# A change to a kernel

A Trainium2 kernel in Tile for eight cores. Each change is traced through the code before it is run; then its result is given, and at the end why.

## The inputs

From the reference program:

~~~python
D_MODEL = 1024
BATCH = 1
SEQ = 256
DEPTH = 1
N_HEADS = 8
HEAD_DIM = 128
ATTN_WIDTH = N_HEADS * HEAD_DIM
CONV_WIDTH = 1024
CONV_K = 3
MOBA_BLOCK = 256
MOBA_TOPK = 3
Q_CHUNK = 8
N_BUCKETS = 32
MAX_DISTANCE = 128
EPS = 1e-6
IN_WIDTHS = (ATTN_WIDTH, ATTN_WIDTH, ATTN_WIDTH, ATTN_WIDTH,
             CONV_WIDTH, CONV_WIDTH, CONV_WIDTH, CONV_WIDTH,
             D_MODEL, D_MODEL)
IN_COLS = sum(IN_WIDTHS)
IN_OFFSETS = tuple(int(o) for o in np.cumsum(IN_WIDTHS)[:-1])
kernel_name = "moba_shortconv_gated_hybrid_layer"
_drawn_inputs = setup_float32
def setup_float32(seed: int = 0) -> dict:
    key = jax.random.key(0)
    ks = jax.random.split(key, 13)
    nrm = jax.random.normal
    f32 = jnp.float32
    return {
        "x": nrm(ks[0], (BATCH, SEQ, D_MODEL), f32),
        "c": nrm(ks[1], (BATCH, D_MODEL), f32),
        "norm_g": 1.0 + 0.05 * nrm(ks[2], (DEPTH, D_MODEL), f32),
        "w_ada": 0.5 * D_MODEL ** -0.5 * nrm(ks[3], (DEPTH, D_MODEL, 3 * D_MODEL), f32),
        "b_ada": 0.1 * nrm(ks[4], (DEPTH, 3 * D_MODEL), f32),
        "w_in": D_MODEL ** -0.5 * nrm(ks[5], (DEPTH, D_MODEL, IN_COLS), f32),
        "conv_w": CONV_K ** -0.5 * nrm(ks[6], (DEPTH, CONV_K, CONV_WIDTH), f32),
        "w_o_attn": ATTN_WIDTH ** -0.5 * nrm(ks[7], (DEPTH, ATTN_WIDTH, D_MODEL), f32),
        "w_o_conv": CONV_WIDTH ** -0.5 * nrm(ks[8], (DEPTH, CONV_WIDTH, D_MODEL), f32),
        "w_out": D_MODEL ** -0.5 * nrm(ks[9], (DEPTH, D_MODEL, D_MODEL), f32),
        "rel_bias": 0.5 * nrm(ks[10], (N_BUCKETS, N_HEADS), f32),
        "final_g": 1.0 + 0.05 * nrm(ks[11], (D_MODEL,), f32),
    }
def setup_float32(seed=0):
    import zlib
    import numpy as np
    out = dict(_drawn_inputs(seed))
    spreads = {}
    factors = {'norm_g': 3.329, 'rel_bias': 4.818}
    for name, (base, spread) in spreads.items():
        noise = np.random.default_rng([zlib.crc32(name.encode()), seed]).standard_normal(out[name].shape)
        drawn = base * np.exp(spread * noise) if base else spread * noise
        out[name] = __import__('jax').numpy.asarray(drawn.astype(out[name].dtype))
    for name, factor in factors.items():
        out[name] = (out[name] * factor).astype(out[name].dtype)
    return out
def setup_inputs():
    return {k: jnp.asarray(v).astype(jnp.bfloat16) for k, v in setup_float32(0).items()}
~~~

## The kernel

This version passes the check below.

~~~python
import math
from contextlib import ExitStack
import ml_dtypes
import numpy as np
from concourse import bass, mybir
BF = mybir.dt.bfloat16
F32 = mybir.dt.float32
ALU = mybir.AluOpType
ACT = mybir.ActivationFunctionType
AX = mybir.AxisListType
MESH = ("core_a", "core_b", "hbm")
PAIR = ("core_a", "core_b")
MASK = -1.0e30
XK = ((0, 2), (2, 4), (4, 8))
CHUNKS = ((0, 128), (128, 64), (192, 64))
def input_shard_spec():
    return {
        "x": (None, MESH, None),
        "c": (None, MESH),
        "w_ada": (None, MESH, None),
        "conv_w": (None, None, PAIR),
        "w_o_attn": (None, PAIR, None),
        "w_o_conv": (None, PAIR, None),
        "w_out": (None, None, MESH),
        "rel_bias": (None, PAIR),
        "final_g": (MESH,),
    }
def _buckets(n):
    n = np.asarray(n)
    nf = np.maximum(n, 1).astype(np.float32)
    large = 16 + (np.log(nf / np.float32(16)) / np.float32(math.log(8.0)) * np.float32(16)).astype(np.int32)
    return np.where(n < 16, n, np.minimum(large, 31))
def _bucket_table():
    t = np.zeros((2, 33, 384), np.float32)
    for j in range(256):
        t[0, int(_buckets(255 - j)), j] = 1.0
    t[0, 32, 256:] = MASK
    t[1, 32, :] = MASK
    t[1, 32, 255] = 0.0
    return t.reshape(66, 384).astype(ml_dtypes.bfloat16)
def _role_table():
    t = np.zeros((2, 128, 4), np.float32)
    t[0, :, 0:3] = (1.0, 0.0, 128 ** -0.5)
    t[1, :, 0:3] = (0.0, 1.0, 1.0)
    return t.reshape(256, 4)
def _after(tc, later, earlier, why):
    tc.add_manual_dep(
        later.ins,
        earlier.ins.name,
        mybir.DependencyInfo(mybir.DependencyClass.Sync, mybir.DependencyReason.DATA),
        reason=why,
    )
def kernel(tc, ins, outs):
    nc = tc.nc
    out = outs[0]
    V, S, G, T, SY = nc.vector, nc.scalar, nc.gpsimd, nc.tensor, nc.sync
    x, c, norm_g, w_ada, b_ada, w_in = (ins[k] for k in ("x", "c", "norm_g", "w_ada", "b_ada", "w_in"))
    conv_w, w_oa, w_oc, w_out = (ins[k] for k in ("conv_w", "w_o_attn", "w_o_conv", "w_out"))
    rel_bias, final_g = ins["rel_bias"], ins["final_g"]
    oh_d = nc.inline_tensor(_bucket_table(), name="oh_tab")
    role_d = nc.inline_tensor(_role_table(), name="role_tab")
    groups = [list(range(8))]
    with (
        tc.sbuf_pool(name="sb", bufs=1) as sb,
        tc.psum_pool(name="ps", bufs=1) as ps,
    ):
        def bank(shape, dt, name):
            return ps.tile(shape, dt, name=name, tag="bank", bufs=8)
        def tile(shape, dt, name):
            return sb.tile(shape, dt, name=name)
        modp = tile([128, 16], F32, "modp")
        mod_all = tile([128, 8, 16], F32, "mod_all")
        gatep = tile([128, 8], F32, "gatep")
        gate_all = tile([128, 8, 8], F32, "gate_all")
        g_own = [tile([128, 2, 128], BF, f"g_own{t}") for t in range(2)]
        yp = [tile([128, 8, 128], BF, f"yp{t}") for t in range(2)]
        y_all = [tile([128, 8, 128], BF, f"y_all{t}") for t in range(2)]
        m_own = [tile([128, n], BF, f"m_own{i}") for i, (_, n) in enumerate(CHUNKS)]
        m_all = [tile([128, 8, 128], BF, f"m_all{t}") for t in range(2)]
        z_own = [tile([128, 128 // (t + 1)], BF, f"z_own{i}") for i, t in enumerate((0, 1, 1))]
        z_all = [tile([128, 8, 128], BF, f"z_all{t}") for t in range(2)]
        sq = [tile([128, t + 1], F32, f"sq{t}") for t in range(2)]
        sq_all = [tile([128, 8, t + 1], F32, f"sq_all{t}") for t in range(2)]
        xs = [tile([128, 32 * (b - a)], BF, f"xs{i}") for i, (a, b) in enumerate(XK)]
        xa = [tile([128, 8, 32 * (b - a)], BF, f"xa{i}") for i, (a, b) in enumerate(XK)]
        x32 = tile([32, 8, 128], BF, "x32")
        xo = tile([32, 8, 128], BF, "xo")
        shared = [t[:] for t in (mod_all, gate_all, *xa, xo, *y_all, *m_all, *z_all, *sq_all)]
        with tc.manual_schedule():
            S.preload_act_table_set("natural_log_exp_and_others")
            pida = S.partition_id()
            oh = tile([33, 384], BF, "oh")
            S.dma_start(out=oh[:], in_=oh_d[bass.ds((pida & 1) * 33, 33), :])
            warm = tile([128, 512], BF, "warm")
            V.memset(warm[:], 0.0)
            brow = tile([128, 128], BF, "brow")
            V.memset(brow[:], 0.0)
            rel = tile([33, 2], BF, "rel")
            V.memset(rel[:], 1.0)
            ngr = tile([8, 128], BF, "ngr")
            S.dma_start(out=ngr[:], in_=norm_g[0].rearrange("(k p) -> k p", p=128))
            S.dma_start(out=rel[0:32, :], in_=rel_bias[:, :])
            role = tile([128, 4], F32, "role")
            ones = tile([128, 224], BF, "ones")
            V.memset(ones[:], 1.0)
            wada = tile([128, 3072], BF, "wada")
            x16 = tile([128, 256], BF, "x16")
            SY.dma_start(out=x16[:], in_=x[0].rearrange("r (q f) -> (r q) f", q=4))
            for a, b in ((0, 512), (512, 2048)):
                SY.dma_start(out=wada[:, a:b], in_=w_ada[0][:, a:b])
            ccol = tile([128, 1], BF, "ccol")
            G.dma_start(out=ccol[:], in_=c[0].unsqueeze(1))
            G.dma_start(out=brow[0:16, :], in_=b_ada[0][0:2048].rearrange("(k p) -> k p", p=128))
            stack = ExitStack()
            cc = stack.enter_context(tc.collective(replica_groups=groups, shared_outs=shared, sems=11))
            ident = tile([128, 128], BF, "ident")
            G.affine_select(
                out=ident[:], in_=ones[:, 0:128], pattern=[[-1, 128]], compare_op=ALU.is_equal, fill=0.0,
                base=0, channel_multiplier=1,
            )
            blk = tile([128, 32], F32, "blk")
            G.affine_select(
                out=blk[:], in_=ones[:, 0:32], pattern=[[-4, 32]], compare_op=ALU.is_ge, fill=0.0,
                base=0, channel_multiplier=1,
            )
            G.affine_select(
                out=blk[:], in_=blk[:], pattern=[[4, 32]], compare_op=ALU.is_ge, fill=0.0,
                base=3, channel_multiplier=-1,
            )
            qrow = tile([128, 128], BF, "qrow")
            V.memset(qrow[:], 0.25)
            bg = tile([128, 128], BF, "bg")
            V.memset(bg[:], 0.0)
            eps = tile([128, 1], F32, "eps")
            V.memset(eps[:], 1e-6)
            def send(i, dst, src):
                cc.remote_dma_broadcast_einops(dst[:], src[:], remote_sem=cc.sems[i], repeat="R p f -> S p R f")
            def recv(i, dst):
                cc.wait_inc(cc.sems[i], 16, acquire=[dst[:]])
            pid = SY.partition_id()
            w_v = w_in[0].rearrange("(k p) n -> p k n", p=128)
            w4 = [tile([128, 8, 256], BF, f"w4_{i}") for i in range(4)]
            def load4(i, ks=slice(0, 8)):
                par = pid & 1
                off = (par * 5120, par * 5120 + 1024, par * 2048 + 2048, par * 4096 + 3072)[i]
                return SY.dma_start(out=w4[i][:, ks, :], in_=w_v[:, ks, bass.ds(off + (pid >> 1) * 256, 256)])
            load4(0)
            junk = tile([128, 512], BF, "junk")
            ms = tile([128, 1], F32, "ms")
            V.tensor_tensor_reduce(
                out=junk[:, 0:256], in0=x16[:], in1=x16[:], scale=1.0 / 1024.0, scalar=0.25e-6,
                op0=ALU.mult, op1=ALU.add, accum_out=ms[:],
            )
            pwarm = bank([128, 512], F32, "pwarm")
            def spin(n, p=pwarm):
                T.matmul(p[:, 0:n], lhsT=warm[:, 0:128], rhs=warm[:, 0:n], start=True, stop=True)
            for _ in range(5):
                spin(512)
            px = bank([128, 2, 128], BF, "px")
            for j in range(2):
                T.transpose(px[:, j, :], x16[:, j * 128 : (j + 1) * 128], ident[:])
            spin(128)
            pss = bank([128, 32], F32, "pss")
            T.matmul(pss[:], lhsT=ms[:].to_broadcast([128, 128]), rhs=blk[:], start=True, stop=True)
            e = tile([128, 1], F32, "e")
            S.activation(e[:], ccol[:], ACT.Exp, scale=-1.0)
            var = tile([128, 32], F32, "var")
            S.activation(var[:], pss[:], ACT.Ln)
            rs = tile([128, 32], F32, "rs")
            S.activation(rs[:], var[:], ACT.Exp, scale=-0.5)
            S.dma_start(out=role[:], in_=role_d[bass.ds((pida & 1) * 128, 128), :])
            S.preload_act_table_set("exp_and_others")
            sc = tile([128, 1], BF, "sc")
            V.tensor_scalar(out=e[:], in0=e[:], scalar1=1.0, scalar2=None, op0=ALU.add)
            V.reciprocal(e[:], e[:])
            V.tensor_tensor(out=sc[:], in0=ccol[:], in1=e[:], op=ALU.mult)
            pm = bank([128, 16], F32, "pm")
            id8 = tile([128, 16], BF, "id8")
            V.tensor_scalar(out=id8[:], in0=ident[:, 0:16], scalar1=0.125, scalar2=None, op0=ALU.mult)
            spin(512)
            def cols(lo, hi):
                for b in range(lo, hi):
                    T.matmul(
                        pm[:, b : b + 1], lhsT=wada[:, b * 128 : (b + 1) * 128], rhs=sc[:], start=(b == 0), stop=False
                    )
            cols(0, 4)
            cols(4, 16)
            T.matmul(pm[:], lhsT=brow[:], rhs=id8[:], start=False, stop=True)
            for i, (a, b) in enumerate(XK):
                if i == 2:
                    i_mod = V.tensor_copy(out=modp[:], in_=pm[:])
                q = (b - a) // 2
                V.tensor_tensor(
                    out=xs[i][:].rearrange("p (q c r) -> p q c r", q=q, c=2),
                    in0=px[:].rearrange("p c (r q) -> p q c r", q=4)[:, a // 2 : b // 2],
                    in1=rs[:].unsqueeze(1).unsqueeze(1).to_broadcast([128, q, 2, 32]), op=ALU.mult,
                )
            send(0, mod_all, modp)
            recv(0, mod_all)
            for i in range(3):
                send(8 + i, xa[i], xs[i])
                recv(8 + i, xa[i])
            sel = tile([32, 224], BF, "sel")
            G.affine_select(
                out=sel[:], in_=ones[0:32, :], pattern=[[-1, 224]], compare_op=ALU.is_equal, fill=0.0,
                base=96, channel_multiplier=1,
            )
            u = [tile([128, 258], BF, f"u{h}") for h in range(2)]
            for h in range(2):
                G.memset(u[h][:, 0:2], 0.0)
            png = bank([128, 8], BF, "png")
            spin(512)
            spin(128)
            T.transpose(png[:], ngr[:], ident[0:8, 0:8])
            erow = tile([2, 384], BF, "erow")
            _after(tc, load4(1, slice(0, 4)), i_mod, "keep the first exchanges ahead of the weight stream")
            load4(1, slice(4, 8))
            load4(3, slice(0, 4))
            toep = tile([128, 2, 256], BF, "toep")
            pe2 = bank([2, 384], F32, "pe2")
            T.matmul(pe2[:], lhsT=rel[:], rhs=oh[:], start=True, stop=True)
            S.copy(erow[:], pe2[:])
            for _ in range(3):
                spin(512)
            ng = tile([128, 8], F32, "ng")
            V.tensor_copy(out=ng[:], in_=png[:])
            mods = tile([128, 16], F32, "mods")
            V.tensor_reduce(out=mods[:], in_=mod_all[:].rearrange("p r b -> p b r"), axis=AX.X, op=ALU.add)
            gs = tile([128, 8], F32, "gs")
            V.scalar_tensor_tensor(out=gs[:], in0=mods[:, 8:16], scalar=1.0, in1=ng[:], op0=ALU.add, op1=ALU.mult)
            hT = [tile([128, 256], BF, f"hT{k}") for k in range(8)]
            def modulate(k):
                i = min(k // 2, 2)
                a = (k - XK[i][0]) * 32
                src = xa[i][:, :, a : a + 32]
                dst = hT[k][:].rearrange("p (R r) -> p R r", r=32)
                if k % 4 != 1:
                    V.tensor_scalar(
                        out=dst, in0=src, scalar1=gs[:, k : k + 1], scalar2=mods[:, k : k + 1], op0=ALU.mult, op1=ALU.add
                    )
                else:
                    S.activation(dst, src, ACT.Identity, scale=gs[:, k : k + 1], bias=mods[:, k : k + 1])
            for k in range(8):
                modulate(k)
            pidv = V.partition_id()
            def proj(i, h, p=None, ks=range(8)):
                p = p or bank([128, 256], F32, f"pj{i}{h}")
                for k in ks:
                    T.matmul(
                        p[:], lhsT=w4[i][:, k, h * 128 : (h + 1) * 128], rhs=hT[k][:], start=(k == 0), stop=(k == 7)
                    )
                return p
            qT = [tile([128, 256], BF, f"qT{h}") for h in range(2)]
            kT = [tile([128, 256], BF, f"kT{h}") for h in range(2)]
            y0 = tile([128, 256], BF, "y0")
            pq = [bank([128, 256], F32, f"pq{h}") for h in range(2)]
            for k in range(8):
                for h in range(2):
                    proj(0, h, pq[h], (k,))
            for h in range(2):
                er = erow[h : h + 1, :]
                SY.dma_start(
                    out=toep[:, h, :], in_=bass.AP(er.tensor, er.offset + 127, [list(er.ap[0]), [-1, 128], [1, 256]])
                )
            rt = tile([128, 6], BF, "rt")
            SY.dma_start(out=rt[:].rearrange("p (j h) -> p j h", h=2), in_=conv_w[0].rearrange("j (h p) -> p j h", p=128))
            load4(3, slice(4, 8))
            load4(2)
            wo = tile([128, 2, 1024], BF, "wo")
            with tc.If((pid & 1) == 0) as cmp:
                SY.dma_start(out=wo[:], in_=w_oa[0].rearrange("(h p) n -> p h n", p=128))
            with cmp.Else():
                SY.dma_start(out=wo[:], in_=w_oc[0].rearrange("(h p) n -> p h n", p=128))
            SY.dma_start(out=wada[:, 2048:3072], in_=w_ada[0][:, 2048:3072])
            SY.dma_start(out=x32[:], in_=x[0].rearrange("r (S f) -> r S f", f=128))
            SY.dma_start(out=bg[0:1, :], in_=b_ada[:, bass.ds(pid * 128 + 2048, 128)])
            wm = [tile([128, 8, 128], BF, f"wm{i}") for i in range(2)]
            for i in range(2):
                SY.dma_start(out=wm[i][:], in_=w_v[:, :, bass.ds(pid * 128 + 8192 + i * 1024, 128)])
            wout = tile([128, 8, 128], BF, "wout")
            wout_v = w_out[0].rearrange("(k p) n -> p k n", p=128)
            for h in range(2):
                S.activation(qT[h][:], pq[h][:], ACT.Copy, scale=role[:, 2:3])
            taps = tile([128, 6], F32, "taps")
            y1 = tile([128, 256], BF, "y1")
            pk = [bank([128, 256], F32, f"pk{h}") for h in range(2)]
            for h in range(2):
                proj(1, h, pk[h], range(0, 4))
            for h in range(2):
                p = proj(1, h, pk[h], range(4, 8))
                V.tensor_copy(out=kT[h][:], in_=p[:])
            V.tensor_tensor(out=u[0][:, 2:258], in0=qT[0][:], in1=kT[0][:], op=ALU.mult)
            V.tensor_scalar(out=taps[:], in0=rt[:, 0:6], scalar1=role[:, 1:2], scalar2=None, op0=ALU.mult)
            G.tensor_scalar(
                out=y0[:], in0=u[0][:, 2:258], scalar1=taps[:, 4:5], scalar2=role[:, 0:1], op0=ALU.mult, op1=ALU.add
            )
            def tap(j):
                V.scalar_tensor_tensor(
                    out=y0[:], in0=u[0][:, j : j + 256], scalar=taps[:, 2 * j : 2 * j + 1], in1=y0[:],
                    op0=ALU.mult, op1=ALU.add,
                )
            pg = [bank([128, 256], F32, f"pg{h}") for h in range(2)]
            proj(3, 0, pg[0], range(0, 4))
            nmax = [tile([128, 1], F32, f"nmax{j}") for j in range(4)]
            ssum = [tile([128, 2], F32, f"ssum{h}") for h in range(2)]
            dp = tile([128, 4, 128], BF, "dp")
            pp = [tile([128, 384], BF, f"pp{h}") for h in range(2)]
            lg = [tile([128, 384], F32, f"lg{h}") for h in range(2)]
            seg = ((0, 128), (128, 384))
            for h in range(2):
                for t in range(2):
                    a, b = seg[t]
                    w = b - a
                    j = 2 * h + t
                    pl = bank([128, 256], F32, f"pl{j}")
                    T.matmul(pl[:, 0:w], lhsT=qT[h][:, t * 128 : (t + 1) * 128], rhs=kT[h][:, 0:w], start=True, stop=True)
                    V.tensor_tensor_reduce(
                        out=lg[h][:, a:b], in0=pl[:, 0:w], in1=toep[:, h, 256 - w : 256], scale=-1.0, scalar=3.0e38,
                        op0=ALU.add, op1=ALU.min, accum_out=nmax[j][:],
                    )
                    if j == 0:
                        V.tensor_tensor(out=u[1][:, 2:258], in0=qT[1][:], in1=kT[1][:], op=ALU.mult)
                    S.activation(
                        pp[h][:, a:b], lg[h][:, a:b], ACT.Exp, scale=-1.0, bias=nmax[j][:], accum_out=ssum[h][:, t : t + 1]
                    )
            proj(3, 0, pg[0], range(4, 8))
            proj(3, 1, pg[1])
            S.activation(y1[:], u[1][:, 2:258], ACT.Identity, scale=taps[:, 5:6], bias=role[:, 0:1])
            cv = [tile([128, 256], F32, f"cv{j}") for j in range(2)]
            for j in range(2):
                G.tensor_tensor(
                    out=cv[j][:], in0=u[1][:, j : j + 256], in1=taps[:, 2 * j + 1 : 2 * j + 2].to_broadcast([128, 256]),
                    op=ALU.mult,
                )
            G.tensor_tensor(out=cv[0][:], in0=cv[0][:], in1=cv[1][:], op=ALU.add)
            G.tensor_tensor(out=y1[:], in0=y1[:], in1=cv[0][:], op=ALU.add)
            tap(1)
            def norm(h):
                V.reciprocal(ssum[h][:], ssum[h][:])
                for t in range(2):
                    V.tensor_scalar(
                        out=dp[:, 2 * h + t, :], in0=ident[:], scalar1=ssum[h][:, t : t + 1], scalar2=None, op0=ALU.mult
                    )
            tg = [tile([128, 256], BF, f"tg{h}") for h in range(2)]
            sg = tile([128, 2, 256], BF, "sg")
            norm(0)
            for h in range(2):
                S.activation(tg[h][:], pg[h][:], ACT.Tanh, scale=0.5)
            norm(1)
            tap(0)
            for h in range(2):
                V.scalar_tensor_tensor(out=sg[:, h, :], in0=tg[h][:], scalar=1.0, in1=pg[h][:], op0=ALU.add, op1=ALU.mult)
            for h, y in enumerate((y0, y1)):
                V.tensor_tensor(out=sg[:, h, :], in0=sg[:, h, :], in1=y[:], op=ALU.mult)
            vv = [tile([128, 256], BF, f"vv{t}") for t in range(2)]
            pv = [bank([128, 256], F32, f"pv{t}") for t in range(2)]
            def values(t, ks=range(8)):
                for k in ks:
                    T.matmul(
                        pv[t][:], lhsT=hT[k][:, t * 128 : (t + 1) * 128], rhs=w4[2][:, k, :], start=(k == 0), stop=(k == 7)
                    )
                if 7 in ks:
                    S.copy(vv[t][:], pv[t][:])
            pT = [tile([128, 2, 128 * (t + 1)], BF, f"pT{t}") for t in range(2)]
            def weights(t):
                pt = bank([128, 2, 128 * (t + 1)], F32, f"pt{t}")
                for h in range(2):
                    for i in range(t + 1):
                        T.matmul(
                            pt[:, h, i * 128 : (i + 1) * 128], lhsT=pp[h][:, (t + i) * 128 : (t + i + 1) * 128],
                            rhs=dp[:, 2 * h + t, :], start=True, stop=True,
                        )
                S.copy(pT[t][:], pt[:])
            def mix(t):
                p = bank([128, 2, 128], F32, f"pa{t}")
                for h in range(2):
                    for i in range(t + 1):
                        T.matmul(
                            p[:, h, :], lhsT=vv[i][:, h * 128 : (h + 1) * 128], rhs=pT[t][:, h, i * 128 : (i + 1) * 128],
                            start=(i == 0), stop=(i == t),
                        )
                V.tensor_tensor(out=g_own[t][:], in0=p[:], in1=sg[:, :, t * 128 : (t + 1) * 128], op=ALU.mult)
            def project(t):
                for b in range(0, 8, 2):
                    if (t, b) == (0, 4):
                        mix(1)
                    p = bank([128, 2, 128], F32, f"yb{b}{t}")
                    for i in range(2):
                        for h in range(2):
                            T.matmul(
                                p[:, i, :], lhsT=wo[:, h, (b + i) * 128 : (b + i + 1) * 128], rhs=g_own[t][:, h, :],
                                start=(h == 0), stop=(h == 1),
                            )
                    if b % 4 == 0:
                        V.tensor_copy(out=yp[t][:, b : b + 2, :], in_=p[:])
                    else:
                        last = S.copy(yp[t][:, b : b + 2, :], p[:])
                cc.remote_dma_broadcast_einops(
                    y_all[t][:], yp[t][:], remote_sem=cc.sems[2 + t], rearrange="R p S f -> S p R f"
                )
                recv(2 + t, y_all[t])
                return last
            pmm = {}
            tm = [tile([128, 2, 128], BF, f"tm{t}") for t in range(2)]
            def mproj(t, i, ks=range(8)):
                if 0 in ks:
                    pmm[t, i] = bank([128, 128], F32, f"pmm{t}{i}")
                for k in ks:
                    T.matmul(
                        pmm[t, i][:], lhsT=wm[i][:, k, :], rhs=hT[k][:, t * 128 : (t + 1) * 128],
                        start=(k == 0), stop=(k == 7),
                    )
            def gate(t, i):
                return S.activation(tm[t][:, i, :], pmm[t, i][:], ACT.Tanh, scale=0.5)
            values(0)
            weights(0)
            weights(1)
            values(1, range(0, 4))
            mix(0)
            values(1, range(4, 8))
            pgt = bank([128, 8], F32, "pgt")
            for b in range(8):
                o = 2048 + b * 128
                T.matmul(pgt[:, b : b + 1], lhsT=wada[:, o : o + 128], rhs=sc[:], start=True, stop=True)
            V.tensor_scalar(out=gatep[:], in0=pgt[:], scalar1=0.25, scalar2=None, op0=ALU.mult)
            cc.remote_dma_broadcast_einops(xo[:], x32[:], remote_sem=cc.sems[1], rearrange="R p S f -> S p R f")
            send(1, gate_all, gatep)
            cc.wait_inc(cc.sems[1], 32, acquire=[gate_all[:], xo[:]])
            i_y0 = project(0)
            _after(
                tc, SY.dma_start(out=wout[:, 0:4, :], in_=wout_v[:, 0:4, :]), i_y0, "let the first exchange go ahead"
            )
            mproj(0, 0)
            gate(0, 0)
            gcol = tile([128, 1], BF, "gcol")
            with nc.allow_low_precision("column operand of a matmul"):
                V.tensor_reduce(
                    out=gcol[:], in_=gate_all[:].rearrange("p r b -> p b r")[:, bass.ds(pidv, 1), :], axis=AX.X, op=ALU.add
                )
            i_y1 = project(1)
            _after(
                tc, SY.dma_start(out=wout[:, 4:8, :], in_=wout_v[:, 4:8, :]), i_y1, "let the second exchange go ahead"
            )
            fg = tile([128, 128], BF, "fg")
            SY.dma_start(out=fg[:], in_=final_g[:].unsqueeze(0).to_broadcast([128, 128]))
            pgb = bank([128, 128], F32, "pgb")
            T.matmul(pgb[:], lhsT=gcol[:].to_broadcast([128, 128]), rhs=ident[:], start=True, stop=False)
            T.matmul(pgb[:], lhsT=qrow[:], rhs=bg[:], start=False, stop=True)
            gb = tile([128, 128], BF, "gb")
            S.copy(gb[:], pgb[:])
            mproj(0, 1)
            gate(0, 1)
            wog = tile([128, 8, 128], BF, "wog")
            ys = tile([128, 4, 128], BF, "ys")
            def gated(ks):
                V.tensor_tensor(
                    out=wog[:, ks, :], in0=wout[:, ks, :], in1=gb[:].unsqueeze(1).to_broadcast([128, 4, 128]), op=ALU.mult
                )
            mms = [tile([128, 2, n], BF, f"mm{i}") for i, (_, n) in enumerate(CHUNKS)]
            def merge(c):
                lo, n = CHUNKS[c]
                t, q = lo // 128, slice(lo % 128, lo % 128 + n)
                py = bank([128, 2, n], F32, f"py{c}")
                src, m = (ys, 2) if c == 0 else (y_all[1], 4)
                for o in range(2):
                    for j in range(m):
                        T.matmul(
                            py[:, o, :], lhsT=ident[:], rhs=src[:, 2 * j + o, q], start=(j == 0), stop=(j == m - 1)
                        )
                V.scalar_tensor_tensor(
                    out=mms[c][:], in0=tm[t][:, :, q], scalar=1.0, in1=py[:], op0=ALU.add, op1=ALU.mult
                )
            def merged(c):
                lo, n = CHUNKS[c]
                t, q = lo // 128, slice(lo % 128, lo % 128 + n)
                V.tensor_tensor(out=m_own[c][:], in0=mms[c][:, 0, :], in1=mms[c][:, 1, :], op=ALU.add)
                cc.remote_dma_broadcast_einops(
                    m_all[t][:, :, q], m_own[c][:], remote_sem=cc.sems[4 + t], repeat="R p f -> S p R f"
                )
            V.tensor_tensor(out=ys[:], in0=y_all[0][:, 0:4, :], in1=y_all[0][:, 4:8, :], op=ALU.add)
            mproj(1, 0, range(0, 4))
            merge(0)
            mproj(1, 0, range(4, 8))
            gate(1, 0)
            merged(0)
            gated(slice(0, 4))
            recv(4, m_all[0])
            mproj(1, 1)
            i_tm = gate(1, 1)
            _after(tc, S.preload_act_table_set("natural_log_exp_and_others"), i_tm, "table for the final norm")
            merge(1)
            merge(2)
            merged(1)
            merged(2)
            gated(slice(4, 8))
            cc.wait_inc(cc.sems[5], 32, acquire=[m_all[1][:]])
            ZC = ((0, 0, 128), (1, 0, 64), (1, 64, 64))
            pz = [bank([128, n], F32, f"pz{c}") for c, (_, _, n) in enumerate(ZC)]
            for c, (t, o, n) in enumerate(ZC):
                for i in range(4):
                    T.matmul(
                        pz[c][:], lhsT=sel[:, 96 - 32 * i : 224 - 32 * i], rhs=xo[:, 4 * t + i, o : o + n],
                        start=(i == 0), stop=False,
                    )
            pw = bank([128, 512], F32, "pw")
            spin(512, pw)
            for c, (t, o, n) in enumerate(ZC):
                p = pz[c]
                for k in range(8):
                    T.matmul(p[:], lhsT=m_all[t][:, k, :], rhs=wog[:, k, o : o + n], start=False, stop=(k == 7))
                V.tensor_tensor(out=z_own[c][:], in0=p[:], in1=fg[:, o : o + n], op=ALU.mult)
                cc.remote_dma_broadcast_einops(
                    z_all[t][:, :, o : o + n], z_own[c][:], remote_sem=cc.sems[6 + t], repeat="R p f -> S p R f"
                )
                i = o // 64
                S.activation(junk[:, 0:n], p[:], ACT.Square, scale=1.0 / 32.0, accum_out=sq[t][:, i : i + 1])
                if c != 1:
                    send(6 + t, sq_all[t], sq[t])
                    cc.wait_inc(cc.sems[6 + t], (2 + t) * 16, acquire=[z_all[t][:], sq_all[t][:]])
            out_v = out[0].rearrange("(t p) (r f) -> p t r f", p=128, f=128)
            fs = [tile([128, 1], F32, f"fs{t}") for t in range(2)]
            ob = [tile([128, 8, 128], BF, f"ob{t}") for t in range(2)]
            def total(t):
                V.tensor_reduce(out=fs[t][:], in_=sq_all[t][:].rearrange("p r i -> p (r i)"), axis=AX.X, op=ALU.add)
                S.activation(fs[t][:], fs[t][:], ACT.Ln, bias=eps[:])
                S.activation(fs[t][:], fs[t][:], ACT.Exp, scale=-0.5)
            for t in range(2):
                total(t)
                for i in range(2):
                    rs_ = slice(i * 4, (i + 1) * 4)
                    V.tensor_scalar(
                        out=ob[t][:, rs_], in0=z_all[t][:, rs_], scalar1=fs[t][:], scalar2=None, op0=ALU.mult
                    )
                    (SY, S)[t * i].dma_start(out=out_v[:, t, rs_], in_=ob[t][:, rs_])
            stack.close()
~~~

## The check

Each version is built for the chip and then run in the instruction-level simulator with its race detector on. The run must end, and the outputs must be finite and agree with the reference within bounds. A version can fail by a data race, a semaphore race, a deadlock, NaN or inf, wrong values, a read of memory that it has not written, or a refusal by the build. The simulator fills memory that was never written with NaN and refuses most reads of bytes that still belong to an earlier tile. Tile gives a tile its slot at its first write; tiles of one tag take their slots in the order in which the code first writes them, while other ready work may be reordered; a deadlock over slots is found when the kernel is built. The race detector takes semaphore waits and drains, with what follows from them, as order. Queue order serves between TensorE's matmuls and transposes, except in the row-tile case below; on another engine it does not order a compute instruction's write after an earlier compute instruction's read, whatever the distance. It also counts as data races, when nothing orders them, two engines on one PSUM bank and 32-partition quadrant, reads included; two matmuls from different row tiles of one tiling mode into one bank and quadrant; and two Pool instructions in which different Q7 cores both read or both write the same 16 partitions, the cores being counted from each operand's start partition. A wait on an engine's compute instruction covers its earlier compute instructions. Most reads of SBUF or PSUM bytes last written under another tensor's name are refused, padding included.

## Change 1, to the kernel above

~~~diff
--- before.py
+++ after.py
@@ -77,10 +77,10 @@
         y_all = [tile([128, 8, 128], BF, f"y_all{t}") for t in range(2)]
         m_own = [tile([128, n], BF, f"m_own{i}") for i, (_, n) in enumerate(CHUNKS)]
         m_all = [tile([128, 8, 128], BF, f"m_all{t}") for t in range(2)]
-        z_own = [tile([128, 128 // (t + 1)], BF, f"z_own{i}") for i, t in enumerate((0, 1, 1))]
+        z_own = [tile([128, 64], BF, f"z_own{i}") for i in range(4)]
         z_all = [tile([128, 8, 128], BF, f"z_all{t}") for t in range(2)]
-        sq = [tile([128, t + 1], F32, f"sq{t}") for t in range(2)]
-        sq_all = [tile([128, 8, t + 1], F32, f"sq_all{t}") for t in range(2)]
+        sq = [tile([128, 2], F32, f"sq{t}") for t in range(2)]
+        sq_all = [tile([128, 8, 2], F32, f"sq_all{t}") for t in range(2)]
         xs = [tile([128, 32 * (b - a)], BF, f"xs{i}") for i, (a, b) in enumerate(XK)]
         xa = [tile([128, 8, 32 * (b - a)], BF, f"xa{i}") for i, (a, b) in enumerate(XK)]
         x32 = tile([32, 8, 128], BF, "x32")
@@ -252,7 +252,7 @@
                 return p
             qT = [tile([128, 256], BF, f"qT{h}") for h in range(2)]
             kT = [tile([128, 256], BF, f"kT{h}") for h in range(2)]
-            y0 = tile([128, 256], BF, "y0")
+            yc = tile([128, 2, 256], BF, "yc")
             pq = [bank([128, 256], F32, f"pq{h}") for h in range(2)]
             for k in range(8):
                 for h in range(2):
@@ -282,7 +282,6 @@
             for h in range(2):
                 S.activation(qT[h][:], pq[h][:], ACT.Copy, scale=role[:, 2:3])
             taps = tile([128, 6], F32, "taps")
-            y1 = tile([128, 256], BF, "y1")
             pk = [bank([128, 256], F32, f"pk{h}") for h in range(2)]
             for h in range(2):
                 proj(1, h, pk[h], range(0, 4))
@@ -291,16 +290,25 @@
                 V.tensor_copy(out=kT[h][:], in_=p[:])
             V.tensor_tensor(out=u[0][:, 2:258], in0=qT[0][:], in1=kT[0][:], op=ALU.mult)
             V.tensor_scalar(out=taps[:], in0=rt[:, 0:6], scalar1=role[:, 1:2], scalar2=None, op0=ALU.mult)
-            G.tensor_scalar(
-                out=y0[:], in0=u[0][:, 2:258], scalar1=taps[:, 4:5], scalar2=role[:, 0:1], op0=ALU.mult, op1=ALU.add
-            )
-            def tap(j):
+            def first_tap(h):
+                G.tensor_scalar(
+                    out=yc[:, h, :], in0=u[h][:, 2:258], scalar1=taps[:, 4 + h : 5 + h], scalar2=role[:, 0:1],
+                    op0=ALU.mult, op1=ALU.add,
+                )
+            def tap(h, j):
                 V.scalar_tensor_tensor(
-                    out=y0[:], in0=u[0][:, j : j + 256], scalar=taps[:, 2 * j : 2 * j + 1], in1=y0[:],
+                    out=yc[:, h, :], in0=u[h][:, j : j + 256], scalar=taps[:, 2 * j + h : 2 * j + h + 1], in1=yc[:, h, :],
                     op0=ALU.mult, op1=ALU.add,
                 )
-            pg = [bank([128, 256], F32, f"pg{h}") for h in range(2)]
-            proj(3, 0, pg[0], range(0, 4))
+            first_tap(0)
+            pgg = bank([128, 2, 256], F32, "pgg")
+            pg = [pgg[:, h, :] for h in range(2)]
+            def gates(h, ks=range(8)):
+                for k in ks:
+                    T.matmul(
+                        pg[h], lhsT=w4[3][:, k, h * 128 : (h + 1) * 128], rhs=hT[k][:], start=(k == 0), stop=(k == 7)
+                    )
+            gates(0, range(0, 4))
             nmax = [tile([128, 1], F32, f"nmax{j}") for j in range(4)]
             ssum = [tile([128, 2], F32, f"ssum{h}") for h in range(2)]
             dp = tile([128, 4, 128], BF, "dp")
@@ -323,35 +331,33 @@
                     S.activation(
                         pp[h][:, a:b], lg[h][:, a:b], ACT.Exp, scale=-1.0, bias=nmax[j][:], accum_out=ssum[h][:, t : t + 1]
                     )
-            proj(3, 0, pg[0], range(4, 8))
-            proj(3, 1, pg[1])
-            S.activation(y1[:], u[1][:, 2:258], ACT.Identity, scale=taps[:, 5:6], bias=role[:, 0:1])
-            cv = [tile([128, 256], F32, f"cv{j}") for j in range(2)]
-            for j in range(2):
-                G.tensor_tensor(
-                    out=cv[j][:], in0=u[1][:, j : j + 256], in1=taps[:, 2 * j + 1 : 2 * j + 2].to_broadcast([128, 256]),
-                    op=ALU.mult,
-                )
-            G.tensor_tensor(out=cv[0][:], in0=cv[0][:], in1=cv[1][:], op=ALU.add)
-            G.tensor_tensor(out=y1[:], in0=y1[:], in1=cv[0][:], op=ALU.add)
-            tap(1)
+            gates(0, range(4, 8))
+            gates(1)
+            cv = tile([128, 256], F32, "cv")
+            G.tensor_tensor(out=cv[:], in0=u[1][:, 0:256], in1=taps[:, 1:2].to_broadcast([128, 256]), op=ALU.mult)
+            first_tap(1)
+            G.tensor_tensor(out=yc[:, 1, :], in0=yc[:, 1, :], in1=cv[:], op=ALU.add)
+            tap(0, 1)
             def norm(h):
                 V.reciprocal(ssum[h][:], ssum[h][:])
                 for t in range(2):
                     V.tensor_scalar(
                         out=dp[:, 2 * h + t, :], in0=ident[:], scalar1=ssum[h][:, t : t + 1], scalar2=None, op0=ALU.mult
                     )
-            tg = [tile([128, 256], BF, f"tg{h}") for h in range(2)]
+            tg = tile([128, 2, 256], BF, "tg")
             sg = tile([128, 2, 256], BF, "sg")
             norm(0)
-            for h in range(2):
-                S.activation(tg[h][:], pg[h][:], ACT.Tanh, scale=0.5)
+            S.activation(tg[:], pgg[:], ACT.Tanh, scale=0.5)
             norm(1)
-            tap(0)
-            for h in range(2):
-                V.scalar_tensor_tensor(out=sg[:, h, :], in0=tg[h][:], scalar=1.0, in1=pg[h][:], op0=ALU.add, op1=ALU.mult)
-            for h, y in enumerate((y0, y1)):
-                V.tensor_tensor(out=sg[:, h, :], in0=sg[:, h, :], in1=y[:], op=ALU.mult)
+            def gated_conv(t):
+                q = slice(t * 128, (t + 1) * 128)
+                V.scalar_tensor_tensor(
+                    out=sg[:, :, q], in0=tg[:, :, q], scalar=1.0, in1=pgg[:, :, q], op0=ALU.add, op1=ALU.mult
+                )
+                V.tensor_tensor(out=sg[:, :, q], in0=sg[:, :, q], in1=yc[:, :, q], op=ALU.mult)
+            tap(0, 0)
+            tap(1, 1)
+            gated_conv(0)
             vv = [tile([128, 256], BF, f"vv{t}") for t in range(2)]
             pv = [bank([128, 256], F32, f"pv{t}") for t in range(2)]
             def values(t, ks=range(8)):
@@ -417,6 +423,7 @@
             weights(1)
             values(1, range(0, 4))
             mix(0)
+            gated_conv(1)
             values(1, range(4, 8))
             pgt = bank([128, 8], F32, "pgt")
             for b in range(8):
@@ -494,7 +501,7 @@
             merged(2)
             gated(slice(4, 8))
             cc.wait_inc(cc.sems[5], 32, acquire=[m_all[1][:]])
-            ZC = ((0, 0, 128), (1, 0, 64), (1, 64, 64))
+            ZC = ((0, 0, 64), (0, 64, 64), (1, 0, 64), (1, 64, 64))
             pz = [bank([128, n], F32, f"pz{c}") for c, (_, _, n) in enumerate(ZC)]
             for c, (t, o, n) in enumerate(ZC):
                 for i in range(4):
@@ -514,9 +521,9 @@
                 )
                 i = o // 64
                 S.activation(junk[:, 0:n], p[:], ACT.Square, scale=1.0 / 32.0, accum_out=sq[t][:, i : i + 1])
-                if c != 1:
+                if i == 1:
                     send(6 + t, sq_all[t], sq[t])
-                    cc.wait_inc(cc.sems[6 + t], (2 + t) * 16, acquire=[z_all[t][:], sq_all[t][:]])
+                    cc.wait_inc(cc.sems[6 + t], 48, acquire=[z_all[t][:], sq_all[t][:]])
             out_v = out[0].rearrange("(t p) (r f) -> p t r f", p=128, f=128)
             fs = [tile([128, 1], F32, f"fs{t}") for t in range(2)]
             ob = [tile([128, 8, 128], BF, f"ob{t}") for t in range(2)]
@@ -524,9 +531,11 @@
                 V.tensor_reduce(out=fs[t][:], in_=sq_all[t][:].rearrange("p r i -> p (r i)"), axis=AX.X, op=ALU.add)
                 S.activation(fs[t][:], fs[t][:], ACT.Ln, bias=eps[:])
                 S.activation(fs[t][:], fs[t][:], ACT.Exp, scale=-0.5)
+            total(0)
             for t in range(2):
-                total(t)
                 for i in range(2):
+                    if (t, i) == (0, 1):
+                        total(1)
                     rs_ = slice(i * 4, (i + 1) * 4)
                     V.tensor_scalar(
                         out=ob[t][:, rs_], in0=z_all[t][:, rs_], scalar1=fs[t][:], scalar2=None, op0=ALU.mult
~~~

### Trace

1. Hunks in order.
- a. `z_own` becomes four [128,64] tiles; `sq` is [128,2] and `sq_all` [128,8,2] for both t.
- b. `y0` is replaced by `yc` [128,2,256]; `y1` is removed.
- c. `first_tap(h)` on G and `tap(h, j)` on V write `yc[:, h, :]`; `pg[0]`, `pg[1]` become halves of one bank `pgg` [128,2,256] F32, filled by `gates`.
- d. Head 1 convolution: one `cv`, `first_tap(1)`, a G add, later `tap(1, 1)`; one Tanh over `pgg`; `gated_conv(t)` works on a 128-column half of both heads.
- e. `gated_conv(1)` is placed after `mix(0)`.
- f. `ZC` has four 64-column chunks, four `pz` banks.
- g. The `sq` send happens when `i == 1`; the wait on `cc.sems[6 + t]` is 48.
- h. `total(0)` runs before the output loop, `total(1)` at (t, i) = (0, 1).

2. Accumulation in `pgg`. Size: 2 × 256 × 4 = 2048 B, one bank exactly; each matmul writes 256 columns inside it. Question: does head 1's `start` damage head 0's sum? The Trainium skill, "PSUM — Partial Sum Buffer", states that a first matmul clears the written-bits of the whole bank on the quadrants written, leaves data alone, and that matmuls complete in program order. Order on T: `gates(0, range(0, 4))` with k = 0 start; four `pl` matmuls with start, in other live tiles and so other banks; `gates(0, range(4, 8))`; `gates(1)`. Head 0's k = 7 is done before head 1's k = 0 clears the bits. Columns 0:256 keep their finished sum, and no later matmul adds to them. Head 1 overwrites at k = 0 and adds for k = 1..7. The two groups never overlap in time.

3. Convolution indices. `rt` is laid out "p (j h)", so column 2j + h is tap j of head h.
- Head 0: `first_tap(0)` uses `taps[:, 4:5]` on `u[0][:, 2:258]` plus `role[:, 0:1]`; `tap(0, 1)` column 2 on `u[0][:, 1:257]`; `tap(0, 0)` column 0 on `u[0][:, 0:256]`.
- Head 1: `cv` = `u[1][:, 0:256]` × column 1 (j = 0); `first_tap(1)` column 5 (j = 2) plus role; G add of `cv`; `tap(1, 1)` column 3 on `u[1][:, 1:257]`.
Each head gets j = 0, 1, 2 once. Head 1 gains one more bf16 rounding, the three roundings head 0 already has.

4. Writers before readers. `u[1][:, 2:258]` is written by V at `j == 0` of the logits loop, before `cv` and `first_tap(1)`; columns 0:2 by `G.memset`. `first_tap(1)` writes `yc[:, 1, :]` before the add reads it, `first_tap(0)` writes `yc[:, 0, :]` before `tap(0, 1)`. `gated_conv(0)` reads `yc[:, :, 0:128]` after all four V/G updates. These are Tile-tracked accesses to one tile, so the G-to-V edges get waits.

5. G neighbours. New sequence: `cv` multiply, `first_tap(1)`, add. All operands are SBUF, start at partition 0 and span 128 partitions, so core k keeps partitions 16k..16k+15 in each instruction, and no two different cores meet on one 16-partition group. `cv` and `first_tap(1)` both read `u[1]` with that same mapping. The add reads both results through tracked read-after-write edges. `first_tap` has two F32 pointer scalars, `taps` and `role`, of one dtype. No G operand lies in PSUM.

6. Removed blocks. The S Identity into `y1` carried waits on `u[1]`, `taps`, `role`; its readers are gone, and later S instructions take their own waits from their tiles. The second `cv` product fed only the removed add.

7. Engines on `pgg`. T writes, S reads in the Tanh, V reads in `gated_conv`. The Tanh reads all of `pgg`, so it waits for `gates(1)`. Both V reads take `tg` as `in0`, written by that Tanh, so S and V are never on the bank together. The V instruction has one PSUM tensor input, `pgg[:, :, q]`, pattern [128,2,128] with step 256 inside the row; output `sg` is SBUF.

8. `sg` halves. `mix(0)` reads `sg[:, :, 0:128]`, after `gated_conv(0)`. `mix(1)` is called inside `project(0)` at (t, b) = (0, 4) and reads columns 128:256; `gated_conv(1)` stands before `project(0)`. Both halves are complete at first read.

9. Slots of tag "bank", 8, with `pgg` now living until `gated_conv(1)`. First writes and release:
- `pwarm` is last used by the three `spin(512)` before `modulate`; `px`, `pss`, `pm`, `png`, `pe2` are released by early reads; `pq`, `pk` after their copies.
- Then `pgg`, `pl0`..`pl3`: five at most beside the draining `pk`; each `pl` is released by its V reduce, which depends on nothing later.
- Then `pv0`, `pt0`, `pt1`, `pv1`, `pa0` with `pgg`: six. By data `gated_conv(1)` needs only `tg`, `pgg`, `yc`, and it takes no new slot.
The hold never reaches eight.

10. Tail slots. `pz0`..`pz3` are all started, then `pw`: five. Earlier live candidates `py1`, `py2`, `pmm[1,1]`, `pgb` are released by `merge` reads, `gate(1, 1)` and the `gb` copy, all placed before. Eight slots suffice.

11. `pz` loop. c = 0: t = 0, o = 0, `xo[:, 0..3, 0:64]`, `wog[:, k, 0:64]`, i = 0. c = 1: o = 64, i = 1. c = 2: t = 1, `xo[:, 4..7, 0:64]`, i = 0. c = 3: o = 64, i = 1. Each chunk has its own bank, start on the first `sel` matmul, stop at k = 7. `z_own[c]` [128,64] matches `p` and `fg[:, o : o + n]`. `sq[t][:, 0]` and `[:, 1]` are both written before the send at `i == 1`. The V multiply and the S Square both read `p` with no data edge; Tile serializes two engines on one bank within a tile, now for four tiles. Squares into `junk[:, 0:64]` are tracked write-after-write on S.

12. Semaphores 6 and 7. One broadcast counts 16, by `recv`. For each t: two `z_all` broadcasts plus one `sq_all` send give 3 × 16 = 48, and the wait is 48. The old formula gave 32 for two transfers and 48 for three, in agreement. The Trainium skill, "DMA: Bandwidth & Descriptors", warns that a partial count on a shared semaphore can be met by another transfer's increments. Here the single wait per semaphore is the full total, and nothing else increments it. `z_all[0]` is covered by columns 0:64 and 64:128, disjoint.

13. Final norm. `total(t)` sums 16 values of `sq_all[t]`: 8 ranks × 2 halves of z²/1024, the mean over 1024 columns. `total(0)` precedes `ob[0]`; `total(1)` runs at (0, 1), after the sems[7] wait in program order and before `ob[1]` reads `fs[1]`. The V wait for `sq_all[1]` depends on sends placed earlier, so no cycle forms.

14. Weighing. No step leads to a fault. The riskiest new access is two accumulation groups in the one bank `pgg`, closed by `gates(0, range(4, 8))` standing before `gates(1)`; next is the 48 count, closed by three transfers per semaphore. SBUF use does not grow noticeably. The forecast is a pass.

Verdict before the run: it passes the check (chance of passing: 88 in 100).

### Result

The version passed the check.

## Why change 1 passed

A near version was refused by the build:

~~~text
ValueError: I-400: Engine Pool is invalid for TensorScalarPtr instruction. Must be DVE. A scalar_tensor_tensor runs only on the Vector engine (DVE), and the compiler refuses the program. Use nc.vector.scalar_tensor_tensor
~~~

From that version to this one (the hunks that bear on the fault; 4 others are left out):

~~~diff
--- before.py
+++ after.py
@@ -296,6 +296,6 @@
                     op0=ALU.mult, op1=ALU.add,
                 )
-            def tap(eng, h, j):
-                eng.scalar_tensor_tensor(
+            def tap(h, j):
+                V.scalar_tensor_tensor(
                     out=yc[:, h, :], in0=u[h][:, j : j + 256], scalar=taps[:, 2 * j + h : 2 * j + h + 1], in1=yc[:, h, :],
                     op0=ALU.mult, op1=ALU.add,
@@ -334,9 +334,9 @@
             gates(0, range(4, 8))
             gates(1)
+            cv = tile([128, 256], F32, "cv")
+            G.tensor_tensor(out=cv[:], in0=u[1][:, 0:256], in1=taps[:, 1:2].to_broadcast([128, 256]), op=ALU.mult)
             first_tap(1)
-            tap(G, 1, 1)
-            tap(V, 0, 1)
-            tap(G, 0, 0)
-            tap(G, 1, 0)
+            G.tensor_tensor(out=yc[:, 1, :], in0=yc[:, 1, :], in1=cv[:], op=ALU.add)
+            tap(0, 1)
             def norm(h):
                 V.reciprocal(ssum[h][:], ssum[h][:])
@@ -356,4 +356,6 @@
                 )
                 V.tensor_tensor(out=sg[:, :, q], in0=sg[:, :, q], in1=yc[:, :, q], op=ALU.mult)
+            tap(0, 0)
+            tap(1, 1)
             gated_conv(0)
             vv = [tile([128, 256], BF, f"vv{t}") for t in range(2)]
~~~

The convolution taps are split over two engines, and the split holds because each engine gets only instructions it can run. The rule comes from the message: `scalar_tensor_tensor` runs only on the Vector engine.

The near version passed the engine as an argument, `eng.scalar_tensor_tensor`, and called `tap(G, 1, 1)`, `tap(G, 0, 0)` and `tap(G, 1, 0)`. The message does not name the call; I-400 is likely the first. This version fixes `V.scalar_tensor_tensor` inside `tap`. Of those three taps, the one that stays on Pool, head 1's j = 0, becomes two `G.tensor_tensor` instructions: a multiply into `cv` by `taps[:, 1:2]`, then an add into `yc[:, 1, :]`. `tap(0, 0)` and `tap(1, 1)` run on V before `gated_conv(0)`, so each head gets j = 0, 1, 2 once. The message names TensorScalarPtr, yet `G.tensor_scalar` with pointer scalars in `first_tap` was built.

The other fragile place is `pgg`, two sums in one 2048 B bank. The Trainium skill, "PSUM — Partial Sum Buffer", states that a first matmul clears the bank's written-bits, not its data. `gates(0, range(4, 8))` stands before `gates(1)`, so head 0 is finished by then. On a chip the reverse order would likely give wrong values (not run).

On a chip. No chip run of this version is shown, and a pass in the simulator leaves that open.

The trace in hindsight. The forecast was right. Steps 2 and 3 decided it: the order of the groups in `pgg` and the tap indices both recount correctly. Step 5 checked the memory and dtype of the G operands but never asked which instructions Pool may run, the point on which the near version was refused; step 1 only recorded `tap` on V.

Step 13 is false in "z²/1024": the Square reads `p`, before the multiply by `fg` that forms `z_own`, so the terms are p²/1024. The count of 16 stands.

Steps 4, 5 and 11 rested on waits that Tile inserts and no printed line shows. The pass settles those waits for the simulator only; that the eight slots of steps 9 and 10 suffice was settled when the kernel was built.

To carry over. When elementwise work is moved from VectorE to GpSimd to balance load, check each instruction against the engine as well as its operands: `scalar_tensor_tensor` is refused on Pool, while the `tensor_tensor` and `tensor_scalar` forms used here were built.
